# A change to a kernel

A Trainium2 kernel in Tile. Each change is traced through the code before it is run; then its result is given, and at the end why.

## The inputs

From the reference program:

~~~python
D_MODEL = 1024
BATCH = 1
SEQ = 512
DEPTH = 2
N_A_LAYERS = DEPTH // 2
N_B_LAYERS = DEPTH - N_A_LAYERS
SSM_GROUP = 16
SSM_GROUPS = D_MODEL // SSM_GROUP
SSM_STATE = 64
SSM_CHUNK = 128
DT_MIN = 1e-3
DT_MAX = 1e-1
HEAD_DIM = 64
N_HEADS = D_MODEL // HEAD_DIM
N_KV_HEADS = N_HEADS // 4
GQA_GROUP = N_HEADS // N_KV_HEADS
WINDOW = 128
ATTN_BLOCK = 128
ROPE_THETA = 500000.0
ROT_DIM = HEAD_DIM // 4
D_FF = 4 * D_MODEL
PLE_DIM = 256
RMS_EPS = 1e-6
NEG_INF = -1e30
RET_HEADS = 8
RET_DK = 64
RET_DV = 128
RET_CHUNK = 128
CONV_W = 1024
CONV_K = 3
MLA_HEADS = 8
MLA_NOPE = 128
MLA_ROPE = 64
MLA_DV = 128
Q_LORA = 384
KV_LORA = 256
ROPE_BASE = 10000.0
EPS = 1e-6
N_EVEN = (DEPTH + 1) // 2
N_ODD = DEPTH // 2
RET_QK = RET_HEADS * RET_DK
RET_V = RET_HEADS * RET_DV
EVEN_SPLITS = (RET_QK, RET_QK, RET_V, RET_V, CONV_W, CONV_W, CONV_W, CONV_W)
EVEN_IN = sum(EVEN_SPLITS)
EVEN_MIX = RET_V + CONV_W
MLA_QK = MLA_NOPE + MLA_ROPE
MLA_V = MLA_HEADS * MLA_DV
def setup_inputs(seed=0):
    out = dict(first_inputs(seed))
    for name, value in second_inputs(seed + 1).items():
        if name != "x":
            out[name + "_2"] = value
    return out
def setup_inputs(seed=0):
    import zlib
    import numpy as np
    out = dict(_drawn_inputs(seed))
    spreads = {}
    factors = {'norm_mix': 3.442,
     'ssm_lambda_re': 8.0,
     'kv_norm': 5.161,
     'attn_sinks': 3.323,
     'norm_ple': 8.0,
     'post_norm_2': 2.852,
     'even_conv_b_2': 8.0,
     'ret_gn_2': 5.016,
     'q_a_norm_2': 8.0,
     'kv_a_norm_2': 4.708}
    for name, (base, spread) in spreads.items():
        noise = np.random.default_rng([zlib.crc32(name.encode()), seed]).standard_normal(out[name].shape)
        drawn = base * np.exp(spread * noise) if base else spread * noise
        out[name] = __import__('jax').numpy.asarray(drawn.astype(out[name].dtype))
    for name, factor in factors.items():
        out[name] = (out[name] * factor).astype(out[name].dtype)
    return out
~~~

## The kernel

This version passes the check below. Parts that the changes do not touch are left out, as marked.

~~~python
import math
from contextlib import ExitStack
import numpy as np
import concourse.bass as bass
import concourse.tile as tile
from concourse import mybir
F32 = mybir.dt.float32
F32R = mybir.dt.float32r
I32 = mybir.dt.int32
AF = mybir.ActivationFunctionType
ALU = mybir.AluOpType
AX = mybir.AxisListType
PSUM = bass.MemoryType.PSUM
DRAM = bass.MemoryType.DRAM
P = 128
S = 512
D = 1024
EPS = 1e-6
NT = D // P
# ... lines 20 to 24 left out
def _weight_chunks(a):
    out = []
    def k8(w, m, k0=0):
        out.append(_tiles(w, [(k, m) for k in range(k0, k0 + 8)]))
    def wo_half(w, k0, mps):
        for mp in mps:
            out.append(_tiles(w, [(k0 + k, mp * 2 + m) for m in range(2) for k in range(4)]))
# ... lines 32 to 57 left out
    for kh in range(2):
# ... lines 59 to 71 left out
        for kp in range(4):
# ... lines 73 to 87 left out
    for m in range(14):
        k8(oin, m)
    qb = a["w_qb_2"][0].reshape(384, 8, 192)
    qb = np.concatenate([qb[:, :, 128:].reshape(384, 512), qb[:, :, :128].reshape(384, 1024)], axis=1)
    kvb = a["w_kvb_2"][0].reshape(256, 8, 256)
    kn = np.ascontiguousarray(kvb[:, :, :128]).reshape(256, 1024)
    vv = np.ascontiguousarray(kvb[:, :, 128:]).reshape(256, 1024)
    for ch in range(2):
        out.append(np.concatenate([vv[k * P:(k + 1) * P, ch * 512:(ch + 1) * 512] for k in range(2)], axis=1))
    for m in range(2):
        out.append(_tiles(qb, [(k, m * 2 + j) for j in range(2) for k in range(3)]))
# ... lines 99 to 108 stand in the diff
_COLS = {n: 8 * i for i, n in enumerate(_GAINS)}
_COLS["sinks"] = 8 * len(_GAINS)
_COLS["inv"] = _COLS["sinks"] + 16
_COLS["sgn"] = _COLS["inv"] + 1
# ... lines 113 to 115 left out
def _consts(a):
    c = np.zeros((P, _NCST), np.float32)
    def put(n, v):
        v = np.asarray(v, np.float32).reshape(-1, P).T
# ... lines 120 to 135 left out
    half = np.arange(P) % 32
# ... lines 137 to 142 left out
def _shape_consts():
    idn = np.eye(P, dtype=np.float32)
# ... lines 145 to 149 left out
    prev = np.where(k > q, 0.0, -1e30).astype(np.float32)
    kc0 = np.concatenate([idn, bones, dmask], axis=1)
    inv = (np.float32(500000.0) ** (-(np.arange(0, 16, 2, dtype=np.float32)) / np.float32(16))).astype(np.float32)
    ang = (np.arange(S, dtype=np.float32)[:, None] * inv[None, :]).astype(np.float32).astype(np.float64)
    cosT = np.ones((P, S), np.float32)
    sinT = np.zeros((P, S), np.float32)
# ... lines 156 to 160 left out
    kc1 = np.concatenate([prev, caus, cosT, sinT], axis=1)
    kc2 = caus
    lg = np.log1p(-np.exp2(-5.0 - np.arange(8)))
    rel = np.arange(S)[None, :] - r[:, None]
    dec = np.where(rel >= 0, np.exp(lg[:, None, None] * np.maximum(rel, 0)) * 0.125, 0.0).astype(np.float32)
    return kc0, kc1, kc2, dec
def pack(a):
    a = {k: np.asarray(v) for k, v in a.items()}
    ch = _weight_chunks(a)
    wts = np.zeros((len(ch), P, 1024), np.float32)
# ... lines 171 to 175 left out
    xs = xc[:, ::-1].transpose(1, 4, 3, 2, 0).reshape(P, 4096)
    xt = x.reshape(64, 8, 8, P).transpose(3, 2, 1, 0).reshape(P, 8, S)
    p0 = a["p"][0, 0].reshape(64, 8, 2, P).transpose(3, 2, 1, 0).reshape(P, 2 * S)
    p1 = a["p"][1, 0].T.reshape(2, P, S).transpose(1, 0, 2).reshape(P, 2 * S)
    pT = np.concatenate([p0, p1], axis=1)
    def gn(v):
        return v.reshape(2, 32, 64).transpose(0, 2, 1).reshape(P, 32)
    lre, lim = gn(a["ssm_lambda_re"][0]), gn(a["ssm_lambda_im"][0])
    ldt = gn(np.broadcast_to(a["ssm_log_dt"][0][:, None], (64, 64)))
    def gnh(v):
        return v.reshape(2, 32, 64, 16).transpose(0, 2, 1, 3).reshape(P, 512)
    br, bi = gnh(a["ssm_b_re"][0]), gnh(a["ssm_b_im"][0])
    cr, ci = (gnh(a[k][0].transpose(0, 2, 1)) for k in ("ssm_c_re", "ssm_c_im"))
    g0 = gnh(np.broadcast_to(a["norm_mix"][0].reshape(64, 1, 16), (64, 64, 16)))
# ... lines 190 to 196 stand in the diff
        self.tc, self.nc, self.io, self.widths = tc, tc.nc, io, widths
        self.es = es
        self.n = 0
        self.wraw = self.pool("wraw", 3)
        self.wh = self.pool("wh", 4)
        self.wl = self.pool("wl", 4)
        self.cp = self.pool("cp", 1)
        self.sqp = self.pool("sqp", 2)
        self.wi_dma = 0
        self.wi_split = 0
        self.wi = 0
        self.raw, self.HL = {}, {}
        self.pend, self.late, self.hold = [], [], False
        self.low, self.look = self.nc.vector, 2
    def pool(self, name, bufs, space=None, es=None, side=None):
        kw = {} if space is None else {"space": space}
        if side is not None:
            kw["side"] = side
        return (es or self.es).enter_context(self.tc.tile_pool(name=name, bufs=bufs, **kw))
    def nm(self, s="t"):
        self.n += 1
        return f"{s}_{self.n}"
    def T(self, pool, shape, tag, dt=F32, **kw):
        return pool.tile(shape, dt, tag=tag, name=self.nm(tag), **kw)
# ... lines 221 to 228 left out
    def _split_high(self):
# ... lines 230 to 235 left out
        self.nc.scalar.activation(H[:, :w], t[:, :w], AF.Copy)
        self.HL[i] = (H, L)
        self.wi_split += 1
        return lambda: self.low.tensor_tensor(L[:, :w], t[:, :w], H.bitcast(F32)[:, :w], ALU.subtract)
    def _split_to(self, j):
        while self.wi_split <= min(j, len(self.widths) - 1):
            self._split_high()()
# ... lines 243 to 257 stand in the diff
    def defer(self, fn):
        self.pend.append(fn)
    def flush(self):
        if self.hold:
            return
        todo, self.late, self.pend = self.late + self.pend, [], []
        for fn in todo:
            nxt = fn()
            if nxt is not None:
                self.late.append(nxt)
    def finish(self):
        self._split_to(self.wi + 2)
        while self.pend or self.late:
            self.flush()
    def g(self, name, m):
        c = _COLS[name] + m
        return self.cst[:, c:c + 1]
    def split(self, src, pool, tag, gain=None, n=S):
        nc = self.nc
        H = self.T(pool, [P, n], tag + "h", F32R)
        L = self.T(pool, [P, n], tag + "l", F32R)
        if gain is None:
            nc.scalar.activation(H, src, AF.Copy)
            nc.vector.tensor_tensor(L, src, H.bitcast(F32), ALU.subtract)
        else:
            nc.scalar.activation(H, src, AF.Copy, scale=gain)
            nc.vector.scalar_tensor_tensor(L, src, gain, H.bitcast(F32), ALU.mult, ALU.subtract)
        return H, L
    def split2(self, src, pool, tag, gain=None):
        H = self.T(pool, [P, S], tag + "h", F32R)
        L = self.T(pool, [P, S], tag + "l", F32R)
        if gain is None:
            self.nc.scalar.activation(H, src, AF.Copy)
        else:
            self.nc.scalar.activation(H, src, AF.Copy, scale=gain)
        def low():
            if gain is None:
                self.nc.vector.tensor_tensor(L, src, H.bitcast(F32), ALU.subtract)
            else:
                self.nc.vector.scalar_tensor_tensor(L, src, gain, H.bitcast(F32), ALU.mult, ALU.subtract)
        return (H, L), low
    def mm3(self, ps, W, ti, x, first, last):
        H, L = W
        mm = self.nc.tensor.matmul
        wh, wl = H[:, ti * P:(ti + 1) * P], L[:, ti * P:(ti + 1) * P]
        mm(ps, wh, x[0], start=first, stop=False)
        mm(ps, wh, x[1], start=False, stop=False)
        mm(ps, wl, x[0], start=False, stop=last)
    def mm3r(self, ps, x, blk, W, c0, n, first, last):
        H, L = W
        mm = self.nc.tensor.matmul
        xh, xl = x[0][:, blk * P:(blk + 1) * P], x[1][:, blk * P:(blk + 1) * P]
        mm(ps, xh, H[:, c0:c0 + n], start=first, stop=False)
        mm(ps, xh, L[:, c0:c0 + n], start=False, stop=False)
        mm(ps, xl, H[:, c0:c0 + n], start=False, stop=last)
    def newton(self, pool, x, tag, n):
        v = self.nc.vector
        y = self.T(pool, [P, n], tag + "y")
        t = self.T(pool, [P, n], tag + "t")
        v.tensor_scalar(y.bitcast(I32), x.bitcast(I32), -0.5, 1597463007.0, ALU.mult, ALU.add)
        for _ in range(3):
            v.tensor_tensor(t, y, y, ALU.mult)
# ... lines 320 to 326 stand in the diff
            nc.scalar.activation(ss, src, AF.Square, **kw)
# ... lines 328 to 338 stand in the diff
        self.ps = k.T(self.psum, [P, S], self.tag)
# ... lines 340 to 347 stand in the diff
        self.tok = k.newton(k.sm, ms, "nr", 4)
        rs = [self.tok]
        if self.ss2 is not None:
            t = k.T(k.sm, [P, 4], "nt2")
            v.tensor_tensor(t, self.tok, self.tok, ALU.mult)
            v.tensor_tensor(t, t, self.ps[:, 4:8], ALU.mult)
            ms2 = k.T(k.sm, [P, 4], "nms2")
            v.tensor_scalar(ms2, t, 1.0 / self.d, EPS, ALU.mult, ALU.add)
            r2 = k.newton(k.sm, ms2, "nr2", 4)
            self.tok2 = k.T(k.sm, [P, 4], "ntok2")
# ... lines 358 to 360 left out
        for r in rs:
            dg = k.T(k.sm, [P, S], "dg", bufs=2)
            v.tensor_tensor(dg.rearrange("p (b c) -> p b c", b=4), k.idn.unsqueeze(1).broadcast_to([P, 4, P]),
                            r.unsqueeze(2).broadcast_to([P, 4, P]), ALU.mult)
            self.dgs.append(dg)
    def stage2(self):
        k, nc = self.k, self.k.nc
        out = []
        for i, dg in enumerate(self.dgs):
            ps = self.ps if i == 0 else k.T(self.psum, [P, S], self.tag)
            nc.tensor.matmul(ps, k.onesm, dg, start=True, stop=True)
            B = k.T(k.sm, [P, S], "r1B" if len(self.dgs) > 1 and i == 0 else "rB", bufs=1 if len(self.dgs) > 1 and i == 0 else 3)
            nc.scalar.activation(B, ps, AF.Copy)
            out.append(B)
# ... lines 375 to 399 stand in the diff
            hook(ms[-1])
def _pp(k, l, psum, pool, xpool, scr):
    nc = k.nc
    pt = k.T(pool, [P, 2, S], "pt", bufs=1)
    nc.sync.dma_start(pt, k.io["pT"].rearrange("p (l j s) -> p l j s", l=2, j=2)[:, l])
# ... lines 405 to 412 left out
    lows = [k._split_high() for _ in range(2)]
# ... lines 414 to 419 left out
    for mq in range(2):
        W = k.wnext(1024)
# ... lines 422 to 429 left out
def _s5(k, open_y, ppd, kpd):
    nc, io = k.nc, k.io
    v, pl, ac, te = nc.vector, nc.gpsimd, nc.scalar, nc.tensor
    with ExitStack() as es:
# ... lines 434 to 448 left out
        with es1:
# ... lines 450 to 501 left out
            Z = k.T(so, [P, 2, 32, 65], "Z")
# ... lines 503 to 787 left out
        for mp in range(4):
# ... lines 789 to 805 left out
def _ple(k, l, xs, norm, psum, fin, es, ppd):
# ... lines 807 to 813 left out
    def ev(m, ps):
# ... lines 815 to 817 left out
        def rest():
            nc.vector.tensor_tensor(z, z, pps[m], ALU.mult)
            if l == 0:
                hn = k.T(k.hp, [P, S], "h", bufs=9)
                nc.vector.tensor_tensor(hn.rearrange("p (c t) -> p t c", t=8),
                                        k.h[m].rearrange("p (t c) -> p t c", t=8),
                                        z.rearrange("p (t c) -> p t c", t=8), ALU.add)
                k.h[m] = hn
            else:
                nc.vector.tensor_tensor(k.h[m], k.h[m], z, ALU.add)
            return fin(m)
        return rest
    for m in range(4):
# ... lines 831 to 844 stand in the diff
def _swa(k, xk, ss, fin, es):
    nc, io = k.nc, k.io
    v, pl, ac, te = nc.vector, nc.gpsimd, nc.scalar, nc.tensor
    pool = k.pool("swa", 1, es=es)
    kc = k.T(pool, [P, 2 * P + 2 * S], "kc1")
    nc.scalar.dma_start(kc, io["kc1"])
    mk = k.T(pool, [P, 2 * P], "mk", F32R)
    v.tensor_copy(mk, kc[:, 0:2 * P])
    cosT, sinT = kc[:, 2 * P:2 * P + S], kc[:, 2 * P + S:]
    sc = 0.125
    c_s = _COLS["sinks"]
    with ExitStack() as es1:
        pm = k.pool("swp", 3, PSUM, es=es1)
        norm = _Norm(k, ss, D, pm, "mm")
        kraw = []
        Ws = [k.wnext(1024) for _ in range(2)]
        for m in range(2):
            kraw.append(k.T(pm, [P, S], "mm", bufs=3))
# ... lines 863 to 875 stand in the diff
            for b in range(4):
                for kk in range(4):
                    k.mm3r(vps[b], xk[kh * 4 + kk], b, W, kk * 256, 256, kh == 0 and kk == 0, kh == 1 and kk == 3)
            if kh == 0:
                norm.stage2()
# ... lines 881 to 888 stand in the diff
            ac.activation(V[:, b], vps[b], AF.Copy, scale=norm.tok[:, b:b + 1])
        kd = [k.T(pool, [P, S], f"kd{g}") for g in range(4)]
        for g in range(4):
            src = kt[g // 2][64 * (g % 2):64 * (g % 2) + 64]
            for hf in range(2):
# ... lines 894 to 913 stand in the diff
            dst = [pA[:, 0:128], pA[:, 128:384], pB[:, 0:256], pB[:, 256:512]]
            for b in range(4):
                k0 = max(b - 1, 0) * P
                te.matmul(dst[b], q[lo:lo + 64, b * P:(b + 1) * P], kk[lo:lo + 64, k0:(b + 1) * P],
                          start=True, stop=False)
# ... lines 919 to 925 stand in the diff
            v.tensor_reduce(mx[:, 1:2], pA[:, 128:384], AX.X, ALU.max)
            v.tensor_reduce(mx[:, 2:4], pB.rearrange("p (b c) -> p b c", b=2), AX.X, ALU.max)
            nm = k.T(pool, [P, 4], "nmx", bufs=2)
# ... lines 929 to 934 stand in the diff
                ac.activation(pt[:, cols[b][0]:cols[b][1]], dst[b], AF.Exp, bias=nm[:, b:b + 1], scale=sc,
                              accum_out=dn[:, b:b + 1])
            ek = k.T(pool, [P, 4], "ek", bufs=2)
            ac.activation(ek, nm, AF.Exp, bias=sk)
            def norm_p():
                v.tensor_tensor(dn, dn, ek, ALU.add)
                v.reciprocal(dn, dn)
                for b in range(4):
                    w = pt[:, cols[b][0]:cols[b][1]]
                    v.tensor_scalar(w, w, dn[:, b:b + 1], None, ALU.mult)
            return pt, norm_p
        def transp(pt):
            tA = k.T(pm, [P, S], "tp", bufs=3)
# ... lines 948 to 953 stand in the diff
            return sT
        ops = {}
        def pv(hh, sT):
            j, r = hh // 2, hh % 2
            if r == 0:
                ops[j] = k.T(pm, [P, S], "tp", bufs=3)
            ps = ops[j]
            g = hh // 4
            for b in range(4):
                o = ps[64 * r:64 * r + 64, b * P:(b + 1) * P]
                if b > 0:
# ... lines 965 to 974 stand in the diff
                    k.mm3(pss[mi], W, mi * 4 + kk, os_[k0 + kk], kk == 0, kk == 3)
            def ev(mp=mp, pss=pss):
                rests = []
                for mi in range(2):
                    m = mp * 2 + mi
                    v.tensor_tensor(k.h[m], k.h[m], pss[mi], ALU.add)
                    if k0:
                        rests.append(fin(m))
                if k0:
                    return lambda: [f() for f in rests] and None
            if k0:
                k.defer(ev)
            else:
                ev()
# ... lines 989 to 1015 stand in the diff
def _tables(k, pool):
    nc, io = k.nc, k.io
    v = nc.vector
    pi = k.T(k.sqp, [P, S], "sq").bitcast(I32)
    nc.scalar.dma_start(pi, io["pos"])
    cosT = k.T(pool, [P, S], "cosT")
    sinT = k.T(pool, [P, S], "sinT")
    v.tensor_copy(sinT, pi)
    v.tensor_scalar(sinT, sinT, k.g("inv", 0), None, ALU.mult)
    kk = k.T(k.sqp, [P, S], "sq")
    _reduce(nc, cosT, sinT, kk)
    nc.scalar.activation(sinT, cosT, AF.Sin)
    nc.scalar.activation(cosT, cosT, AF.Sin, scale=0.5)
# ... lines 1029 to 1032 left out
def _even(k, xs, norm, cosT, sinT, psum, es, ys, ss, residual):
    nc, io = k.nc, k.io
    v, pl, ac, te = nc.vector, nc.gpsimd, nc.scalar, nc.tensor
    mix = [None] * 16
    with ExitStack() as es1:
        pool = k.pool("ev", 1, es=es1)
        pm = psum
        qk = ys
        rc = k.T(pool, [P, S], "rc")
        rs = k.T(pool, [P, S], "rs")
# ... lines 1043 to 1112 left out
        prev = None
        sgs = {}
        for hh in range(8):
            W = k.wnext(1024)
# ... lines 1117 to 1130 left out
            prev = (hh, rn)
        def w_out(kh, before_last=None):
            for m in range(8):
                if m == 1:
                    continue
                ms = [0, 1] if m == 0 else [m]
                Ws = [k.wnext(1024) for _ in ms]
                pss = [k.T(psum, [P, S], "mm") for _ in ms]
                for kk in range(8):
                    if kk == 7 and m == 0 and before_last:
                        before_last()
                    for W, ps in zip(Ws, pss):
                        k.mm3(ps, W, kk, mix[kh * 8 + kk], kk == 0, kk == 7)
                def ev(ms=ms, pss=pss):
                    for m, ps in zip(ms, pss):
                        if kh == 0:
# ... lines 1147 to 1153 stand in the diff
    with ExitStack() as es1:
        pool = k.pool("evc", 2, es=es1)
        pm = psum
        rr = k.T(pool, [P, S], "rr", bufs=1)
        pl.tensor_tensor(rr, rB, rB, ALU.mult)
        for f in range(8):
# ... lines 1160 to 1162 left out
            for part in range(4):
                W = k.wnext(1024)
# ... lines 1165 to 1167 left out
                def ev(part=part, ps=ps, u=u, y=y, t=t, f=f):
# ... lines 1169 to 1175 left out
                    elif part == 2:
                        v.tensor_tensor(t, ps, rB, ALU.mult)
                        pl.tensor_tensor(y, y, t, ALU.mult)
                    else:
                        g = k.T(pool, [P, S], "cg")
                        v.tensor_tensor(g, ps, rB, ALU.mult)
                        ac.activation(g, g, AF.Silu)
                        v.tensor_tensor(y, y, g, ALU.mult)
                        mix[8 + f] = k.split(y, k.x, "xa")
                k.defer(ev)
        k.finish()
# ... lines 1187 to 1200 stand in the diff
        nc.scalar.dma_start(kc, io["kc2"])
        mk = k.T(pool, [P, P], "mk", F32R)
        v.tensor_copy(mk, kc)
        cqs, cks = [], []
        krp = k.T(k.x, [P, S], "xah")
        rc = k.T(pool, [P, S], "rc")
        rs = k.T(pool, [P, S], "rs")
        with ExitStack() as es1:
            pm = k.pool("odp", 8, PSUM, es=es1)
            norm = _Norm(k, ss, D, pm, "mm")
            ssq = k.T(k.sm, [P, S], "ss", bufs=3)
# ... lines 1212 to 1215 left out
            def ev(m, ps):
# ... lines 1217 to 1229 left out
                else:
                    t = k.T(k.sqp, [P, S], "sq")
                    v.tensor_tensor(t, ps, norm.B, ALU.mult)
                    ac.activation(gate[m - 6], t, AF.Silu)
            def hook(m):
# ... lines 1235 to 1237 left out
                    nq.stage1()
                elif m == 9:
                    nq.stage2()
                elif m == 10:
# ... lines 1242 to 1253 stand in the diff
            for ch in range(2):
                W = k.wnext(1024)
                for b in range(4):
                    ps = k.T(pm, [P, S], "tp", bufs=3)
                    for kk in range(2):
                        k.mm3r(ps, cks[kk], b, W, kk * S, S, kk == 0, kk == 1)
                    ac.activation(V[:, b, ch * S:(ch + 1) * S], ps, AF.Copy, scale=nk.tok[:, b:b + 1])
            qr = []
            pend = None
            for mp in range(2):
                W = k.wnext(768)
                for mi in range(2):
                    ps = k.T(pm, [P, S], "tp", bufs=3)
                    for kk in range(3):
                        k.mm3(ps, W, mi * 3 + kk, cqs[kk], kk == 0, kk == 2)
                    if pend:
# ... lines 1270 to 1276 stand in the diff
                if hh % 2 == 0:
                    Wc["q"] = k.wnext(768)
                mi = hh % 2
                ps = k.T(pm, [P, S], "mm2", bufs=2)
                for kk in range(3):
                    k.mm3(ps, Wc["q"], mi * 3 + kk, cqs[kk], kk == 0, kk == 2)
                if hh % 2 == 0:
                    Wc["k"] = k.wnext(512)
                ps2 = k.T(pm, [P, S], "mm2", bufs=2)
                for kk in range(2):
                    k.mm3(ps2, Wc["k"], mi * 2 + kk, cks[kk], kk == 0, kk == 1)
# ... lines 1288 to 1293 left out
            def scores(hh):
                lo = 64 * (hh % 2)
                tl = {j: k.T(pm, [P, S], "sc", bufs=3) for j in range(3)}
                dst = [None] * 4
# ... lines 1298 to 1306 left out
            def softmax(dst):
                pt = k.T(pool, [P, 1280], "pt", bufs=2)
                nm = k.T(pool, [P, 4], "mx", bufs=2)
                dn = k.T(pool, [P, 4], "dn", bufs=2)
                for b in (3, 2, 1, 0):
                    v.tensor_reduce(nm[:, b:b + 1], dst[b], AX.X, ALU.max)
                    v.tensor_scalar(nm[:, b:b + 1], nm[:, b:b + 1], -sc, None, ALU.mult)
                    ac.activation(pt[:, offs[b]:offs[b] + (b + 1) * P], dst[b], AF.Exp, bias=nm[:, b:b + 1],
                                  scale=sc, accum_out=dn[:, b:b + 1])
                v.reciprocal(dn, dn)
                for b in range(4):
                    w = pt[:, offs[b]:offs[b] + (b + 1) * P]
                    v.tensor_scalar(w, w, dn[:, b:b + 1], None, ALU.mult)
                return pt
            def transp(pt):
                out = []
                for kb in range(4):
                    n = 4 - kb
                    tp = k.T(pm, [P, S], "tp", bufs=3)
                    for b in range(kb, 4):
                        te.transpose(tp[:, (b - kb) * P:(b - kb + 1) * P],
                                     pt[:, offs[b] + kb * P:offs[b] + (kb + 1) * P], k.idn)
                    s = k.T(pool, [P, n * P], f"sT{kb}")
                    if kb % 2 == 0:
                        v.tensor_copy(s, tp[:, :n * P])
                    else:
                        ac.activation(s, tp[:, :n * P], AF.Copy)
                    out.append(s)
                return out
            def pv(hh, sT):
                ps = k.T(pm, [P, S], "tp", bufs=3)
                for b in range(4):
                    for kb in range(b + 1):
                        te.matmul(ps[:, b * P:(b + 1) * P], V[:, kb, hh * P:(hh + 1) * P],
                                  sT[kb][:, (b - kb) * P:(b - kb + 1) * P], start=kb == 0, stop=kb == b)
# ... lines 1342 to 1359 stand in the diff
            prev = None
            for hh in range(8):
                d = scores(hh)
                if prev is not None:
                    sT = transp(prev)
                cur = softmax(d)
                if hh + 2 < 8:
                    proj(hh + 2)
                else:
                    out_first(hh - 6)
# ... lines 1370 to 1404 stand in the diff
    i0, i1 = stages.index(start), stages.index(stop)
    run = stages[i0:i1 + 1]
    with ExitStack() as es:
        es.enter_context(tc.manual_schedule())
        k = _K(tc, io, widths, es)
        v, pl, ac, te = nc.vector, nc.gpsimd, nc.scalar, nc.tensor
        dp = k.pool("dram", 1, DRAM)
# ... lines 1412 to 1417 stand in the diff
        ac.dma_start(kc, io["kc0"])
        k.idn, k.bones, k.dmask = kc[:, 0:P], kc[:, P:2 * P], kc[:, 2 * P:]
        k.idnr = k.T(k.cp, [P, P], "idnr", F32R)
        v.tensor_copy(k.idnr, k.idn)
        k.onesm = k.T(k.cp, [P, P], "ones")
        v.memset(k.onesm, 1.0)
        k.onesc = k.onesm[:, 0:1]
        gfp = k.T(k.cp, [P, 8], "gfp")
        v.tensor_tensor(gfp, k.cst[:, _COLS["norm_final"]:_COLS["norm_final"] + 8],
                        k.cst[:, _COLS["pre0"]:_COLS["pre0"] + 8], ALU.mult)
# ... lines 1428 to 1436 left out
        state = {}
        es_x = ExitStack()
        es_h = [None]
# ... lines 1440 to 1442 left out
        def fin(gain, tag):
            ss = new_ss()
            xs = [None] * 8
            state["ss"], state["xs"] = ss, xs
            def f(m):
                h = k.h[m]
                xs[m], low = k.split2(h, k.x, tag, gain=k.g(gain, m))
                def rest():
                    low()
                    k.ss_add(ss, h, m == 0)
                return rest
# ... lines 1454 to 1456 left out
        def load_h(src, bufs=9):
            es_h[0] = ExitStack()
            k.hp = k.pool(k.nm("hp"), 1, es=es_h[0], side="right")
            k.h = []
            for m in range(8):
                t = k.T(k.hp, [P, S], "h", bufs=bufs)
                ac.dma_start(t, src[m])
                k.h.append(t)
# ... lines 1465 to 1528 left out
        if "swa" in run:
            def swa(f):
                xs, ss = state["xs"], state["ss"]
# ... lines 1532 to 1536 left out
        if "ple1" in run or start == "even":
            ss1, ss2 = new_ss(), new_ss()
            xe = [None] * 8
            def fin_e(m):
                h = k.h[m]
                xe[m], low = k.split2(h, k.x, "xb", gain=gfp[:, m:m + 1])
                def rest():
# ... lines 1544 to 1547 left out
                return rest
# ... lines 1549 to 1553 left out
        if stop in stages[:6]:
            for m in range(8):
                nc.sync.dma_start(out[m], k.h[m])
            es_h[0].close()
# ... lines 1558 to 1569 stand in the diff
            es_h[0].close()
            with ExitStack() as e2:
                pm = k.pool("evp", 8, PSUM, es=e2)
                yp = k.pool("yp", 1, es=e2)
                ys = [k.T(yp, [P, S], f"y{m}") for m in range(8)]
                ss = new_ss()
                n = _Norm(k, ss1, D, pm, "mm", ss2=ss2)
                def residual():
                    load_h(hd, bufs=8)
                    for m in range(8):
# ... lines 1580 to 1602 stand in the diff
    import concourse.bacc as _bacc
    import concourse.tile as _tile
    from concourse.bass_utils import run_bass_kernel_spmd as _run
    arrs, widths = pack(inputs)
    nc = _bacc.Bacc("TRN2", target_bir_lowering=False, num_devices=1)
    arrays, io = {}, {}
# ... lines 1609 to 1617 stand in the diff
~~~

## The check

Each version is built for the chip and then run in the instruction-level simulator with its race detector on. The run must end, and the outputs must be finite and agree with the reference within bounds. A version can fail by a data race, a semaphore race, a deadlock, NaN or inf, wrong values, a read of memory that it has not written, or a refusal by the build. The simulator fills memory that was never written with NaN and refuses most reads of bytes that still belong to an earlier tile. Tile gives a tile its slot at its first write; tiles of one tag take their slots in the order in which the code first writes them, while other ready work may be reordered; a deadlock over slots is found when the kernel is built.

## Change 1, to the kernel above

~~~diff
--- before.py
+++ after.py
@@ -99,10 +99,10 @@
     for hp in range(4):
         out.append(_tiles(qb, [(k, 4 + hp * 2 + j) for j in range(2) for k in range(3)]))
         out.append(_tiles(kn, [(k, hp * 2 + j) for j in range(2) for k in range(2)]))
-    wo_half(a["odd_w_out_2"][0], 0, range(2))
-    wo_half(a["odd_w_out_2"][0], 4, range(2))
-    for m in range(4, 8):
-        k8(a["odd_w_out_2"][0], m)
+    oo = a["odd_w_out_2"][0]
+    for k0, half in ((0, 0), (0, 1), (4, None), (6, None)):
+        for kp, hf in ([(k0, half), (k0 + 2, half)] if half is not None else [(k0, 0), (k0, 1)]):
+            out.append(np.concatenate([oo[k * P:(k + 1) * P, hf * 512:(hf + 1) * 512] for k in (kp, kp + 1)], axis=1))
     return out
 _GAINS = ["norm_mlp0", "norm_ple0", "kv_norm", "norm_mix1", "norm_mlp1", "norm_ple1", "norm_final",
           "pre0", "post0", "pre1", "post1", "qa", "kva", "gn", "cw0", "cw1", "cw2", "cb"]
@@ -190,7 +190,8 @@
     s5p = np.concatenate([lre, lim, ldt, br, bi, g0, cr, ci], axis=1)
     kc0, kc1, kc2, dec = _shape_consts()
     pos = np.ascontiguousarray(np.broadcast_to(a["positions_2"].reshape(1, S), (P, S))).astype(np.int32)
-    r = dict(wts=wts, xs=xs, xt=xt, pT=pT, s5p=s5p, cst=_consts(a), kc0=kc0, kc1=kc1, kc2=kc2, dec=dec, pos=pos)
+    gpost = np.broadcast_to(a["post_norm_2"][1][None, :], (P, D))
+    r = dict(gpost=gpost, wts=wts, xs=xs, xt=xt, pT=pT, s5p=s5p, cst=_consts(a), kc0=kc0, kc1=kc1, kc2=kc2, dec=dec, pos=pos)
     return {k: np.ascontiguousarray(v) for k, v in r.items()}, widths
 class _K:
     def __init__(self, tc, io, widths, es):
@@ -243,15 +244,18 @@
     def w_ahead(self):
         self._dma_to(self.wi + 2)
         self._split_to(self.wi)
-    def wnext(self, width):
+    def wnext(self, width, side=None):
         i = self.wi
         assert self.widths[i] == width, (i, self.widths[i], width)
         lows = []
         while self.wi_split <= min(i + self.look, len(self.widths) - 1):
             lows.append(self._split_high())
         self.flush()
-        for f in lows:
-            f()
+        if side is not None:
+            side.extend(lows)
+        else:
+            for f in lows:
+                f()
         self._dma_to(i + self.look + 2)
         self.wi += 1
         return self.HL.pop(i)
@@ -320,7 +324,7 @@
             v.scalar_tensor_tensor(t, t, -0.5, x, ALU.mult, ALU.mult)
             v.scalar_tensor_tensor(y, t, 1.5, y, ALU.add, ALU.mult)
         return y
-    def ss_add(self, ss, src, first, gain=None):
+    def ss_add(self, ss, src, first, gain=None, last=False):
         nc = self.nc
         kw = {} if gain is None else {"scale": gain}
         if first:
@@ -328,11 +332,14 @@
         else:
             sq = self.T(self.sqp, [P, S], "sq")
             nc.scalar.activation(sq, src, AF.Square, **kw)
-            nc.gpsimd.tensor_tensor(ss, ss, sq, ALU.add)
+            if last:
+                self.rest = sq
+            else:
+                nc.gpsimd.tensor_tensor(ss, ss, sq, ALU.add)
 class _Norm:
-    def __init__(self, k, ss, d, psum, psum_tag, pre=None, ss2=None):
+    def __init__(self, k, ss, d, psum, psum_tag, ss2=None, rest=None):
         self.k, self.ss, self.d, self.psum, self.tag = k, ss, d, psum, psum_tag
-        self.ss2 = ss2
+        self.ss2, self.rest = ss2, rest
         self.B = None
     def stage1(self):
         k, nc = self.k, self.k.nc
@@ -340,8 +347,10 @@
         srcs = [self.ss] + ([self.ss2] if self.ss2 is not None else [])
         for i, s in enumerate(srcs):
             for b in range(4):
-                nc.tensor.matmul(self.ps[:, i * 4 + b:i * 4 + b + 1], s[:, b * P:(b + 1) * P], k.onesc,
-                                 start=True, stop=True)
+                o = self.ps[:, i * 4 + b:i * 4 + b + 1]
+                nc.tensor.matmul(o, s[:, b * P:(b + 1) * P], k.onesc, start=True, stop=self.rest is None)
+                if self.rest is not None:
+                    nc.tensor.matmul(o, self.rest[:, b * P:(b + 1) * P], k.onesc, start=False, stop=True)
         v = nc.vector
         ms = k.T(k.sm, [P, 4], "nms")
         v.tensor_scalar(ms, self.ps[:, 0:4], 1.0 / self.d, EPS, ALU.mult, ALU.add)
@@ -375,25 +384,26 @@
         self.B = out[0]
         if len(out) > 1:
             self.B2 = out[1]
-def _dense(k, psum, tag, xs, n, evac, norm=None, order=None, hook=None):
-    order = order or list(range(8))
+def _dense(k, psum, tag, xs, n, evac, norm=None, hook=None, g=2, pre=None):
     if norm is not None:
         k.hold = True
-    for m0 in range(0, n, 1):
-        if m0 == 1:
-            continue
-        ms = [0, 1] if m0 == 0 and n > 1 else [m0]
+    groups = [list(range(g))] + [[m] for m in range(g, n)]
+    for i, ms in enumerate(groups):
+        look, k.look = k.look, min(k.look, 4 - len(ms))
         Ws = [k.wnext(1024) for _ in ms]
+        k.look = look
         pss = [k.T(psum, [P, S], tag) for _ in ms]
-        for j, kk in enumerate(order):
+        for kk in range(8):
+            if pre is not None and i == 0:
+                pre(kk)
             for W, ps in zip(Ws, pss):
-                k.mm3(ps, W, kk, xs[kk], j == 0, j == 7)
+                k.mm3(ps, W, kk, xs[kk], kk == 0, kk == 7)
         for m, ps in zip(ms, pss):
             k.defer(lambda m=m, ps=ps: evac(m, ps))
         if norm is not None:
-            if m0 == 0:
+            if i == 0:
                 norm.stage1()
-            elif m0 == 2:
+            elif i == 1:
                 norm.stage2()
                 k.hold = False
         if hook is not None:
@@ -831,14 +841,17 @@
         load(m)
     _dense(k, psum, "mm", xs, 8, ev, norm, hook=lambda m: load(m + 3))
     k.finish()
-def _rope(k, pool, ps, rc, rs, out):
+def _rope(k, pool, ps, rc, rs, out, late=False):
     nc = k.nc
     raw = k.T(pool, [P, S], "raw", bufs=3)
     for q in range(4):
         o = 32 * (q ^ 1)
         nc.scalar.activation(raw[o:o + 32], ps[32 * q:32 * q + 32], AF.Copy)
-    nc.vector.tensor_tensor(out, ps, rc, ALU.mult)
+    if not late:
+        nc.vector.tensor_tensor(out, ps, rc, ALU.mult)
     def rest():
+        if late:
+            nc.vector.tensor_tensor(out, ps, rc, ALU.mult)
         nc.vector.tensor_tensor(raw, raw, rs, ALU.mult)
         nc.gpsimd.tensor_tensor(out, out, raw, ALU.add)
     return rest
@@ -863,13 +876,13 @@
         for kk in range(8):
             for m in range(2):
                 k.mm3(kraw[m], Ws[m], kk, xk[kk], kk == 0, kk == 7)
+        xq = [k.split(k.h[m], k.x, "xb", gain=k.g("norm_mix1", m)) for m in range(8)]
         norm.stage1()
         rc = k.T(pool, [P, S], "rc")
         rs = k.T(pool, [P, S], "rs")
         kt = [k.T(pool, [P, S], f"kt{m}") for m in range(2)]
         later = []
         V = k.T(pool, [P, 4, 256], "V")
-        xq = []
         vps = [k.T(pm, [P, 256], "tp", bufs=3) for _ in range(3)] + [k.T(pm, [P, 256], "sc", bufs=2)]
         for kh in range(2):
             W = k.wnext(1024)
@@ -881,8 +894,6 @@
                 v.tensor_tensor(rc, cosT, norm.B, ALU.mult)
                 v.tensor_tensor(rs, sinT, norm.B, ALU.mult)
                 later = [_rope(k, pool, kraw[m], rc, rs, kt[m]) for m in range(2)]
-            for m in range(kh * 4, kh * 4 + 4):
-                xq.append(k.split(k.h[m], k.x, "xb", gain=k.g("norm_mix1", m)))
         for f in later:
             f()
         for b in range(4):
@@ -894,20 +905,31 @@
                 nc.sync.dma_start(kd[g][64 * hf:64 * hf + 64], src)
         qs, os_ = {}, [None] * 8
         qp = {}
+        side = []
         def qproj(j, half):
             if half == 0:
-                qp[j] = (k.wnext(1024), k.T(pm, [P, S], "mm", bufs=3))
+                qp[j] = (k.wnext(1024, side), k.T(pm, [P, S], "mm", bufs=3))
             W, ps = qp[j]
             for kk in range(half * 4, half * 4 + 4):
                 k.mm3(ps, W, kk, xq[kk], kk == 0, kk == 7)
             if half == 1:
                 o = k.T(pool, [P, S], "q", bufs=3)
-                qs[j] = (o, _rope(k, pool, ps, rc, rs, o))
+                qs[j] = o
+                f = _rope(k, pool, ps, rc, rs, o, late=j > 1)
+                if j > 1:
+                    side.append(f)
+                else:
+                    f()
+                    run_side()
                 del qp[j]
+        def run_side():
+            for f in side:
+                f()
+            side.clear()
         def scores(hh):
             j, r = hh // 2, hh % 2
             lo = 64 * r
-            q = qs[j][0]
+            q = qs[j]
             kk = kd[hh // 4]
             pA = k.T(pm, [P, S], "sc", bufs=2)
             pB = k.T(pm, [P, S], "sc", bufs=2)
@@ -919,7 +941,7 @@
                 te.matmul(dst[b], k.idnr, mk[:, P:] if b == 0 else mk, start=False, stop=True)
             return pA, pB, dst
         cols = [(0, 128), (128, 384), (384, 640), (640, 896)]
-        def softmax(hh, sc_t):
+        def maxima(hh, sc_t):
             pA, pB, dst = sc_t
             mx = k.T(pool, [P, 4], "mx", bufs=2)
             v.tensor_reduce(mx[:, 0:1], pA[:, 0:128], AX.X, ALU.max)
@@ -929,6 +951,10 @@
             sk = k.cst[:, c_s + hh:c_s + hh + 1]
             v.tensor_scalar(nm, mx, sc, sk, ALU.mult, ALU.max)
             v.tensor_scalar(nm, nm, -1.0, None, ALU.mult)
+            return nm
+        def softmax(hh, sc_t, nm):
+            dst = sc_t[2]
+            sk = k.cst[:, c_s + hh:c_s + hh + 1]
             pt = k.T(pool, [P, 896], "pt", bufs=2)
             dn = k.T(pool, [P, 4], "dn", bufs=2)
             for b in range(4):
@@ -948,6 +974,8 @@
             tB = k.T(pm, [P, S], "tp", bufs=3)
             for i in range(7):
                 te.transpose((tA if i < 4 else tB)[:, (i % 4) * P:(i % 4 + 1) * P], pt[:, i * P:(i + 1) * P], k.idn)
+            return tA, tB
+        def evac_t(tA, tB):
             sT = k.T(pool, [P, 7, P], "sT", bufs=2)
             v.tensor_copy(sT[:, 0:4].rearrange("p a b -> p (a b)"), tA)
             ac.activation(sT[:, 4:7].rearrange("p a b -> p (a b)"), tB[:, 0:384], AF.Copy)
@@ -965,10 +993,11 @@
                     te.matmul(o, V[:, b - 1, 64 * g:64 * g + 64], sT[:, 2 * b - 1], start=True, stop=False)
                 te.matmul(o, V[:, b, 64 * g:64 * g + 64], sT[:, 2 * b], start=b == 0, stop=True)
             if r == 1:
-                os_[j] = k.split(ps, k.x, "xa")
+                os_[j], low = k.split2(ps, k.x, "xa")
+                side.append(low)
                 del ops[j]
         def wo(k0, mp):
-            W = k.wnext(1024)
+            W = k.wnext(1024, None if k0 else side)
             pss = [k.T(pm, [P, S], "mm", bufs=3) for _ in range(2)]
             for kk in range(4):
                 for mi in range(2):
@@ -989,27 +1018,27 @@
         for j in range(2):
             qproj(j, 0)
             qproj(j, 1)
-        for j in range(2):
-            qs[j][1]()
         prev = None
         for hh in range(16):
             t = scores(hh)
             if prev is not None:
-                sT = transp(prev)
-            pt, norm_p = softmax(hh, t)
+                tt = transp(prev)
+            nm = maxima(hh, t)
+            if prev is not None:
+                sT = evac_t(*tt)
+            pt, norm_p = softmax(hh, t, nm)
+            run_side()
             norm_p()
             j2 = hh // 2 + 2
             if j2 < 8:
                 qproj(j2, hh % 2)
             else:
                 wo(0, hh - 12)
-            if 2 < j2 < 9 and hh % 2 == 0:
-                qs[j2 - 1][1]()
             if prev is not None:
                 pv(hh - 1, sT)
             prev = pt
-        sT = transp(prev)
-        pv(15, sT)
+        pv(15, evac_t(*transp(prev)))
+        run_side()
         for mp in range(4):
             wo(4, mp)
         k.finish()
@@ -1147,7 +1176,7 @@
                             ac.activation(ys[m], ps, AF.Copy)
                         else:
                             v.tensor_tensor(ys[m], ys[m], ps, ALU.add)
-                            k.ss_add(ss, ys[m], m == 0)
+                            k.ss_add(ss, ys[m], m == 0, last=m == 7)
                 k.defer(ev)
         w_out(0, lambda: head_mix(*prev, sgs[7]))
         k.finish()
@@ -1187,14 +1216,14 @@
     residual()
     w_out(1)
     k.finish()
-def _odd(k, xs, ss, cosT, sinT, es, reload):
+def _odd(k, xs, ss, cosT, sinT, es, park, unload):
     nc, io = k.nc, k.io
     v, pl, ac, te = nc.vector, nc.gpsimd, nc.scalar, nc.tensor
     outer = k.pool("odo", 1, es=es)
     sc = 192.0 ** -0.5
     gate = [k.T(outer, [P, S], f"gate{m}") for m in range(8)]
     mix = [None] * 8
-    ys = [None] * 8
+    ys = {}
     with ExitStack() as esp:
         pool = k.pool("od", 1, es=esp)
         kc = k.T(pool, [P, P], "kc2")
@@ -1242,12 +1271,14 @@
                     nk.stage1()
                 elif m == 11:
                     nk.stage2()
-            _dense(k, pm, "mm", xs, 14, ev, norm, hook=hook)
+            _dense(k, pm, "mm", xs, 14, ev, norm, hook=hook, g=3, pre=lambda m: park(m, pm))
             k.finish()
+        unload()
+        pool0, pool = pool, k.pool("oda", 1, es=esp)
         with ExitStack() as es2:
             pm = k.pool("odp2", 2, PSUM, es=es2)
-            rc2 = k.T(pool, [P, S], "rc")
-            rs2 = k.T(pool, [P, S], "rs")
+            rc2 = k.T(pool0, [P, S], "rc")
+            rs2 = k.T(pool0, [P, S], "rs")
             v.tensor_tensor(rc2, cosT, nq.B, ALU.mult)
             v.tensor_tensor(rs2, sinT, nq.B, ALU.mult)
             V = k.T(pool, [P, 4, D], "V")
@@ -1270,7 +1301,7 @@
                         pend()
                     o = k.T(k.x, [P, S], "xah" if mp == 0 else "xal")
                     qr.append(o)
-                    pend = _rope(k, pool, ps, rc2, rs2, o)
+                    pend = _rope(k, pool0, ps, rc2, rs2, o)
             qn, kn = {}, {}
             Wc = {}
             def proj(hh):
@@ -1342,18 +1373,19 @@
                 t = k.T(pool, [P, S], "ot")
                 v.tensor_tensor(t, ps, gate[hh], ALU.mult)
                 mix[hh] = k.split(t, k.x, "xb")
-            def out_first(mp):
-                W = k.wnext(1024)
-                pss = [k.T(pm, [P, S], "mm2", bufs=2) for _ in range(2)]
-                for kk in range(4):
-                    for mi in range(2):
-                        k.mm3(pss[mi], W, mi * 4 + kk, mix[kk], kk == 0, kk == 3)
-                def ev_o():
-                    for mi in range(2):
-                        m = mp * 2 + mi
-                        ys[m] = k.T(outer, [P, S], f"gate{m}")
-                        ac.activation(ys[m], pss[mi], AF.Copy)
-                k.defer(ev_o)
+            Wo = []
+            def out_first(i):
+                hf = i // 2
+                if i % 2 == 0:
+                    Wo[:] = [k.wnext(1024) for _ in range(2)]
+                for b in (2 * (i % 2), 2 * (i % 2) + 1):
+                    ps = k.T(pm, [P, S], "mm2", bufs=2)
+                    for kk in range(4):
+                        k.mm3r(ps, mix[kk], b, Wo[kk // 2], kk % 2 * S, S, kk == 0, kk == 3)
+                    def ev_o(b=b, ps=ps):
+                        ys[b, hf] = k.T(outer, [P, S], f"gate{4 * hf + b}")
+                        ac.activation(ys[b, hf], ps, AF.Copy)
+                    k.defer(ev_o)
             proj(0)
             pend()
             proj(1)
@@ -1370,35 +1402,47 @@
                 if prev is not None:
                     pv(hh - 1, sT)
                 prev = cur
-            pv(7, transp(prev))
+            out_first(2)
+            sT = transp(prev)
+            k.flush()
+            out_first(3)
+            pv(7, sT)
             k.finish()
-    reload()
+    return ys, mix
+def _odd_out(k, ys, mix, hT, out, es):
+    nc, io = k.nc, k.io
+    v, pl, ac = nc.vector, nc.gpsimd, nc.scalar
     pm = k.pool("owp", 8, PSUM, es=es)
-    ssy = k.T(k.sm, [P, S], "ss", bufs=3)
-    n = _Norm(k, ssy, D, pm, "mm")
-    def add(m, ps, first, acc):
-        if acc:
-            v.tensor_tensor(ys[m], ys[m], ps, ALU.add)
-        else:
-            ys[m] = k.T(outer, [P, S], f"gate{m}")
-            ac.activation(ys[m], ps, AF.Copy)
-        k.ss_add(ssy, ys[m], first)
-    for mp in range(2):
+    pool = k.pool("ow", 2, es=es)
+    G = k.T(pool, [P, D], "G", bufs=1)
+    ac.dma_start(G, io["gpost"])
+    ps = {}
+    def part(W, b, hf, k0, last):
+        for kk in range(2):
+            k.mm3r(ps[b, hf], mix[k0 + kk], b, W, kk * S, S, not last and kk == 0, last and kk == 1)
+    for hf in range(2):
         W = k.wnext(1024)
-        pss = [k.T(pm, [P, S], "mm") for _ in range(2)]
-        for kk in range(4):
-            for mi in range(2):
-                k.mm3(pss[mi], W, mi * 4 + kk, mix[4 + kk], kk == 0, kk == 3)
-        for mi in range(2):
-            k.defer(lambda m=mp * 2 + mi, ps=pss[mi]: add(m, ps, m == 0, True))
-    for m in range(4, 8):
-        W = k.wnext(1024)
-        ps = k.T(pm, [P, S], "mm")
-        for kk in range(8):
-            k.mm3(ps, W, kk, mix[kk], kk == 0, kk == 7)
-        k.defer(lambda m=m, ps=ps: add(m, ps, False, False))
-    k.finish()
-    return ys, ssy, pm
+        for b in range(4):
+            ps[b, hf] = k.T(pm, [P, S], "mm")
+            part(W, b, hf, 4, False)
+    Ws = [k.wnext(1024) for _ in range(2)]
+    for b in range(4):
+        s2 = k.T(pool, [P, 2], "s2")
+        for hf in range(2):
+            part(Ws[hf], b, hf, 6, True)
+        for hf in range(2):
+            y = ys[b, hf]
+            v.tensor_tensor(y, y, ps[b, hf], ALU.add)
+            sq = k.T(k.sqp, [P, S], "sq")
+            ac.activation(sq, y, AF.Square, scale=1.0 / 32.0, accum_out=s2[:, hf:hf + 1])
+            pl.tensor_tensor(y, y, G[:, hf * S:(hf + 1) * S], ALU.mult)
+        ms = k.T(pool, [P, 1], "ms")
+        v.scalar_tensor_tensor(ms, s2[:, 0:1], EPS, s2[:, 1:2], ALU.add, ALU.add)
+        r = k.newton(pool, ms, "or", 1)
+        for hf in range(2):
+            y = ys[b, hf]
+            v.scalar_tensor_tensor(y, y, r, hT[b][:, hf * S:(hf + 1) * S], ALU.mult, ALU.add)
+            (nc.sync if hf == 0 else ac).dma_start(out[b, :, hf * S:(hf + 1) * S], y)
 def body(tc, io, out, widths, start="s5", stop="odd"):
     nc = tc.nc
     stages = ["s5", "mlp0", "ple0", "swa", "mlp1", "ple1", "even", "odd"]
@@ -1412,6 +1456,7 @@
         ppd = k.T(dp, [2, 8, P, S], "ppd")
         kpd = k.T(dp, [16, 8, 8, 240], "kpd")
         hd = k.T(dp, [8, P, S], "hd")
+        ht = k.T(dp, [4, P, D], "ht")
         k.cst = k.T(k.cp, [P, _NCST], "cst")
         ac.dma_start(k.cst, io["cst"])
         kc = k.T(k.cp, [P, 2 * P + 16], "kc0")
@@ -1558,12 +1603,12 @@
             es_x.close()
             return
         def finish(ys, ss, post, psum, each):
-            n = _Norm(k, ss, D, psum, "mm")
+            n = _Norm(k, ss, D, psum, "mm", rest=k.rest)
             n.stage1()
             n.stage2()
             for m in range(8):
                 v.scalar_tensor_tensor(ys[m], ys[m], k.g(post, m), n.B, ALU.mult, ALU.mult)
-                pl.tensor_tensor(k.h[m], k.h[m], ys[m], ALU.add)
+                v.tensor_tensor(k.h[m], k.h[m], ys[m], ALU.add)
                 each(m)
         cosT, sinT = _tables(k, k.pool("tab", 1))
         if "even" in run:
@@ -1580,23 +1625,30 @@
                         v.scalar_tensor_tensor(k.h[m], k.h[m], k.g("norm_final", m), n.B, ALU.mult, ALU.mult)
                 _even(k, xe, n, cosT, sinT, pm, e2, ys, ss, residual)
                 f = fin("pre1", "xb")
-                def each(m):
-                    f(m)()
-                    nc.gpsimd.dma_start(hd[m], k.h[m])
-                finish(ys, ss, "post0", pm, each)
+                finish(ys, ss, "post0", pm, lambda m: f(m)())
             if stop == "even":
                 for m in range(8):
                     nc.sync.dma_start(out[m], k.h[m])
                 es_h[0].close()
                 es_x.close()
                 return
-        else:
-            for m in range(8):
-                nc.gpsimd.dma_start(hd[m], k.h[m])
-        es_h[0].close()
+        def park(m, psum):
+            tp = k.T(psum, [P, 4, P], "mm")
+            for b in range(4):
+                te.transpose(tp[:, b], k.h[m][:, b * P:(b + 1) * P], k.idn)
+            t = k.T(k.sm, [P, 4, P], "dg", bufs=2)
+            ac.activation(t, tp, AF.Copy)
+            nc.sync.dma_start(ht[:, :, m * P:(m + 1) * P].rearrange("b p c -> p b c"), t)
         with ExitStack() as e2:
-            ys, ss, pm = _odd(k, state["xs"], state["ss"], cosT, sinT, e2, lambda: load_h(hd, bufs=8))
-            finish(ys, ss, "post1", pm, lambda m: nc.sync.dma_start(out[m], k.h[m]))
+            ys, mix = _odd(k, state["xs"], state["ss"], cosT, sinT, e2, park, lambda: es_h[0].close())
+            es_h[0] = ExitStack()
+            hp = k.pool("htp", 4, es=es_h[0], side="right")
+            hT = []
+            for b in range(4):
+                t = k.T(hp, [P, D], "hT")
+                ac.dma_start(t, ht[b])
+                hT.append(t)
+            _odd_out(k, ys, mix, hT, out, e2)
         es_h[0].close()
         es_x.close()
 def kernel(**inputs):
@@ -1609,9 +1661,9 @@
     for name, a in arrs.items():
         arrays[f"in_{name}"] = a
         io[name] = nc.dram_tensor(f"in_{name}", a.shape, mybir.dt.from_np(a.dtype), kind="ExternalInput").ap()
-    out = nc.dram_tensor("out_0", (NT, P, S), F32, kind="ExternalOutput").ap()
+    out = nc.dram_tensor("out_0", (4, P, D), F32, kind="ExternalOutput").ap()
     with _tile.TileContext(nc) as tc:
         body(tc, io, out, widths)
     r = _run(nc, [arrays], core_ids=[0])
     y = np.asarray(r.results[0]["out_0"])
-    return np.ascontiguousarray(y.reshape(D, S).T).reshape(1, S, D)
+    return y.reshape(1, S, D)
~~~

### Trace

**1. The diff, hunk by hunk.**
- `_weight_chunks`: the last eight chunks of `odd_w_out_2` become row-pair by column-half tiles of [128,1024].
- `pack`: new input `gpost` [128,1024].
- `wnext`: optional `side` list that delays the low halves.
- `ss_add`/`_Norm`: the last square stays in `k.rest` and is added by a second matmul.
- `_dense`: first group of `g`, `look` cut to `4 - len(ms)`, and a `pre` hook.
- `_rope`: `late`.
- `_swa`: `xq` split earlier; `side`, `maxima`, `evac_t`; `split2` for `os_`.
- `_even`: `last=m == 7`.
- `_odd`: `park`, `unload`, pool `oda`, token-major `out_first`.
- `_odd_out`: new, with 8 PSUM tiles.
- `body`: DRAM `ht`; `kernel`: output (4,128,1024).

**2. Chunk order against use.** The packed order is rows (0,1) h0, (2,3) h0, (0,1) h1, (2,3) h1, (4,5) h0, (4,5) h1, (6,7) h0, (6,7) h1: eight, as before (2+2+4). `out_first(0)` takes two chunks and reads `Wo[kk // 2]` at `kk % 2 * S`, which is rows 0..3 of h0. `out_first(2)` takes the h1 pair. `_odd_out` takes rows 4,5 for `hf` 0 and 1, then `Ws` for rows 6,7. All agree, and widths stay 1024.

**3. Do three weights at once exceed the four `wh` slots?** `finish` has split through `wi+2`. With `look` 1, `wnext(i)` adds nothing new, `wnext(i+1)` needs i+2, and `wnext(i+2)` splits i+3. Four are live. The next group splits i+4 and i+5 into slots whose readers are already issued. With `Wo`, wnext(c+1) splits c+3, again four live. Raw loads run two ahead of the splits, in three slots.

**4. Delayed lows in `_swa`.** Is an L half read before it is written? `qproj(0,0)` delays chunk i+2; `run_side()` at the end of `qproj(0,1)` writes it. In the loop a chunk is split two `wnext` calls before use, and `run_side` stands in each trip after `softmax`. At hh=15 the remainder is emptied by the `run_side()` after the last `pv`, ahead of `wo(4, ...)`. Every low precedes its reader.

**5. Late ropes.** `qproj(j,1)` runs at hh=2j-3. Its rest runs at hh=2j-2, before `scores(2j)`. For j=7: projected at hh=11, finished at hh=12 before `wo(0,0)` takes two of the three "mm" slots. That order is sound.

**6. "tp" slots with `split2`.** After `pv(1)` in trip hh=2, `ps` stays held for its low until trip 3's `run_side`. Trip 3 first takes tA and tB: three tiles in three slots. `evac_t` frees tA and tB, and `pv(2)` takes one for the next `ops`. Slots come from the free pool, so three suffice.

**7. `k.rest`.** `ss_add` for m=7 leaves `sq`. No later square stands between it and `finish`'s `stage1`. Each column does `start=True, stop=self.rest is None`, then `start=False, stop=True`. The Trainium skill's PSUM page says a first matmul clears the whole bank's bits; here each column's pair closes before the next column starts, and only bits are cleared. The sums survive.

**8. `park`.** Three accumulators plus eight transposes use tag "mm" with 8 slots. Each transpose is copied by `ac.activation(t, tp, AF.Copy)` at once, so its slot returns while the accumulators hold three. `tp[:, b]` gets the transpose of `k.h[m]` block b, and the store puts it at `ht[b, p, m*P+c]`. Eight m cover D; `ac.dma_start(t, ht[b])` comes later, on tracked tiles. All eight parks precede `unload()`, so `k.h` is still open. fp32 transpose into PSUM and an ACT copy out are legal accesses.

**9. `oda` and closures.** `pool` is rebound after `k.finish()`, so deferred functions that used the old one have run. `raw`, `rc` and `rs` stay in `pool0`. V (16 KiB), `pt` (10 KiB) and the sT tiles move to `oda`, opened after the 16 KiB of h is freed, so the first phase is relieved by more than h costs.

**10. `out_first` and "mm2", `bufs=2`.** At hh=6 `out_first(0)` fills two tiles and defers both copies. At hh=7 `out_first(1)` has no `wnext`, hence no flush inside it. `transp`, `softmax` and `pv` show no flush. The end has `k.flush()` between `out_first(2)` and `out_first(3)`; the loop shows none between (0) and (1). Does the third "mm2" tile wait for ever? In strict code order it does: ACT reaches `ev_o` of b=0 only after the split of `mix[6]`, which needs `pv(6)` on TensorE behind the blocked matmuls. The body of `scores` is left out in part, and may flush. Under the stated slot rule, other ready work may be moved: `ev_o` reads a finished PSUM tile and writes `gate0`, free since `pv(0)`, so it is ready and can go first. How `manual_schedule` limits that is not printed. The cycle is possible, not certain.

**11. `gate` reuse.** `ys[b,1]` goes to gate4..7. The explicit flush runs only b=0,1 (gate4, gate5), after `pv(5)`. The copies to gate6 and gate7 run in `k.finish()`, after `pv(7)` has read `gate[7]`. The late `pv(7)` causes no stale read.

**12. `_odd_out`.** Eight groups sit one per bank. `start` is set only for `not last and kk == 0`, and the second pass accumulates with `start` false into the same bank, so no other group clears its bits. Square with scale 1/32 sums y²/1024 per half, and `ms = s2_0 + EPS + s2_1` is the mean. The accumulators come before `pl` multiplies y by G in place, an ordered hazard on a tracked tile. GpSimd touches only SBUF there. `newton` with n=1 yields a [128,1] scalar. The final line adds `hT[b]`, and out[b,p,:] is token b·128+p, so `y.reshape(1, S, D)` is right. `gpost` takes `post_norm_2[1]`; the left-out `put` for "post1" presumably holds the same.

**13. Weighing.** Layout, numbers, PSUM flags and slot lifetimes close on printed lines. The riskiest new access is the third "mm2" tile at hh=7. It is closed only by the readiness of `ev_o`, or by an unseen flush in `scores`; if neither helps, a slot deadlock at build comes first. A pass is forecast, narrowly.

Verdict before the run: it passes the check (chance of passing: 56 in 100).

### Result

The version deadlocked.

~~~text
DeadlockException: Deadlock detected!
Tile wraw_2742_14481 (needed by I-14482, InstDMACopy from kernel.py::227) is waiting for a slot of tag 'wraw' of pool 'wraw' (bufs=3); all of that tag's slots are held by wraw_2703_14312, wraw_2706_14318, wraw_2739_14475.
Tile mm2_2727_14420 (needed by I-14421, InstMatmult from kernel.py::314) is waiting for a slot of tag 'mm2' of pool 'odp2' (bufs=2); all of that tag's slots are held by mm2_2707_14320, mm2_2708_14333.
If the tiles on a line above must be live at the same time, raise bufs= for their tag or give some of them another tag.
  line 1665, in kernel: with _tile.TileContext(nc) as tc:
~~~

## Trying a fix

Step 10 found it: `mm2_2727_14420` is the third "mm2" tile, in `out_first(1)`. `mm2_2707_14320` and `mm2_2708_14333` await the copies deferred by `out_first(0)`. The `wraw` line follows. A flush must precede the odd calls' tiles; inside `out_first` it serves both pairs.

~~~diff
--- before.py
+++ after.py
@@ -1379,4 +1379,6 @@
                 if i % 2 == 0:
                     Wo[:] = [k.wnext(1024) for _ in range(2)]
+                else:
+                    k.flush()
                 for b in (2 * (i % 2), 2 * (i % 2) + 1):
                     ps = k.T(pm, [P, S], "mm2", bufs=2)
~~~

The two `ev_o` copies now enter the code before the third "mm2" tile is written, and they write gate0 and gate1, long since read. The copies to gate6 and gate7 still wait for `k.finish()` after `pv(7)`. The tail's own flush stays and finds nothing harmful. No space is added. The remaining risk is a fault the deadlock hid, such as values in `_odd_out`. Chance of passing: 80 in 100.

The patched version passed the check.

The run confirms that a flush ahead of the third "mm2" tile closes the deadlock and that nothing behind it fails the check; it does not test the flush inside `out_first(3)` alone, and the patched version was not run on a chip. The patch cures the fault, with all of change 1 kept. In the tail the older `k.flush()` still issues the copies of `out_first(2)`, so the flush in `else:` is the redundant one there.

## Why change 1 failed

The deciding rule comes from the message: a first write waits for a slot, and copies written later in the code were not moved ahead of it. In trip hh=7 the test `if i % 2 == 0:` is false, so `k.wnext(1024)` and the `self.flush()` in it are skipped. Before change 1 every `out_first` called `wnext`, and that flush protected these tiles.

On a chip. The build stops while the instructions are being ordered, so no program exists and nothing reaches a chip.

The trace in hindsight. Step 10 found the cycle, then left it open: "Under the stated slot rule, other ready work may be moved". Its false statement is that `ev_o` "can go first": that ready work may be moved does not say that this copy would be, and the slots stayed held. The printed `es.enter_context(tc.manual_schedule())` spoke for keeping the written order, though how strictly was not printed.

The diff gave a firmer sign. The change itself puts `k.flush()` between `out_first(2)` and `out_first(3)`, while the same pair (0), (1) in the loop has none.

Step 10 also leaned on a possible flush in the unseen part of `scores`; the message shows the slots still held. Step 13 therefore weighted the verdict wrongly. Step 3's count of four live weights holds, and the patched version showed no second fault.

To carry over. When a change drops a call that also flushed deferred readers of a tag's tiles, count the tiles of that tag held between two flushes against `bufs`, and do not count on a reader written later being moved ahead of the blocked write.
